# A change to a kernel

A Trainium2 kernel in raw Bass for eight cores. Each change is traced through the code before it is run; then its result is given, and at the end why.

## The inputs

From the reference program:

~~~python
D_MODEL = 2048
BATCH = 1
SEQ = 256
DEPTH = 1
MLA_HEADS = 8
MLA_NOPE = 128
MLA_ROPE = 64
MLA_QK = MLA_NOPE + MLA_ROPE
MLA_V = 128
MLA_Q_RANK = 768
MLA_KV_RANK = 512
MLA_WIDTH = MLA_HEADS * MLA_V
ROPE_THETA = 10000.0
Q_BLOCK = 128
MOBA_HEADS = 8
MOBA_HEAD_DIM = 128
MOBA_WIDTH = MOBA_HEADS * MOBA_HEAD_DIM
MOBA_BLOCK = 256
MOBA_TOPK = 3
MOBA_Q_CHUNK = 16
MIX_WIDTH = MLA_WIDTH + MOBA_WIDTH
IN_SPLITS = [MLA_Q_RANK, MLA_KV_RANK, MLA_ROPE, MOBA_WIDTH, MOBA_WIDTH, MOBA_WIDTH]
IN_COLS = sum(IN_SPLITS)
PEER_HEADS = 8
PEER_NKEYS = 128
PEER_EXPERTS = PEER_NKEYS * PEER_NKEYS
PEER_DKEY = 256
PEER_TOPK = 16
PEER_TOKEN_CHUNK = 128
EPS = 1e-6
NEG = -1e30
kernel_name = 'hymba_mla_moba_peer_layer'
_drawn_inputs = setup_inputs
def setup_inputs(seed: int = 0) -> dict:
    key = jax.random.key(seed)
    ks = jax.random.split(key, 22)
    L = DEPTH
    def nrm(k, shape, scale):
        return jax.random.normal(k, shape, jnp.float32) * scale
    def gain(k, shape):
        return 1.0 + 0.02 * jax.random.normal(k, shape, jnp.float32)
    return {
        'x': nrm(ks[0], (BATCH, SEQ, D_MODEL), 1.0),
        'c': nrm(ks[1], (BATCH, D_MODEL), 1.0),
        'w_ada': nrm(ks[2], (L, D_MODEL, 6 * D_MODEL), 0.5 * D_MODEL ** -0.5),
        'b_ada': nrm(ks[3], (L, 6 * D_MODEL), 0.01),
        'g_pre_mix': gain(ks[4], (L, D_MODEL)),
        'w_in': nrm(ks[5], (L, D_MODEL, IN_COLS), D_MODEL ** -0.5),
        'g_q_lat': gain(ks[6], (L, MLA_Q_RANK)),
        'w_uq': nrm(ks[7], (L, MLA_Q_RANK, MLA_HEADS * MLA_QK), MLA_Q_RANK ** -0.5),
        'g_kv_lat': gain(ks[8], (L, MLA_KV_RANK)),
        'w_ukv': nrm(ks[9], (L, MLA_KV_RANK, MLA_HEADS * (MLA_NOPE + MLA_V)), MLA_KV_RANK ** -0.5),
        'g_out_mla': gain(ks[10], (L, MLA_WIDTH)),
        'g_out_moba': gain(ks[11], (L, MOBA_WIDTH)),
        'w_out': nrm(ks[12], (L, MIX_WIDTH, D_MODEL), MIX_WIDTH ** -0.5),
        'g_post_mix': gain(ks[13], (L, D_MODEL)),
        'g_pre_ffn': gain(ks[14], (L, D_MODEL)),
        'w_peer_q': nrm(ks[15], (L, D_MODEL, PEER_HEADS * PEER_DKEY), D_MODEL ** -0.5),
        'sub_keys_1': nrm(ks[16], (L, PEER_HEADS, PEER_NKEYS, PEER_DKEY // 2), (PEER_DKEY // 2) ** -0.5),
        'sub_keys_2': nrm(ks[17], (L, PEER_HEADS, PEER_NKEYS, PEER_DKEY // 2), (PEER_DKEY // 2) ** -0.5),
        'u_experts': nrm(ks[18], (L, PEER_EXPERTS, D_MODEL), D_MODEL ** -0.5),
        'v_experts': nrm(ks[19], (L, PEER_EXPERTS, D_MODEL), (PEER_HEADS * PEER_TOPK) ** -0.5),
        'g_post_ffn': gain(ks[20], (L, D_MODEL)),
    }
def setup_inputs(seed=0):
    import zlib
    import numpy as np
    out = dict(_drawn_inputs(seed))
    spreads = {}
    factors = {'g_q_lat': 4.474, 'g_post_ffn': 8.0}
    for name, (base, spread) in spreads.items():
        noise = np.random.default_rng([zlib.crc32(name.encode()), seed]).standard_normal(out[name].shape)
        drawn = base * np.exp(spread * noise) if base else spread * noise
        out[name] = __import__('jax').numpy.asarray(drawn.astype(out[name].dtype))
    for name, factor in factors.items():
        out[name] = (out[name] * factor).astype(out[name].dtype)
    return out
~~~

## The kernel

This version passes the check below.

~~~python
from contextlib import ExitStack
import numpy as np
import concourse.bass as bass
from concourse import mybir
CORES = 8
P = 128
D = 2048
T = 256
OWN = T // CORES
KD = D // P
QR, KVR, ROPE, HD, MH = 768, 512, 64, 128, 8
KQ, KKV = QR // P, KVR // P
HW = MH * HD
NK, PH, PK = 128, 8, 16
EXPERTS = NK * NK
HS = P // OWN
LISTS = 2 * PH // HS
HR = PH // HS
CB = 512
CC = CB // P
EPS = 1e-6
BIG = -1e30
WRING = 4
RING = 4
SLOT = 2 * D
ROWS = 4
QUARTERS = 4
QC = KD // QUARTERS
QW = 2 * QC * P
QT = KD // 4
WT = KD // 2
G_GATE1, G_SHIFT2, G_SCALE2 = QUARTERS, QUARTERS + 1, QUARTERS + 2
ADA_TILES = QUARTERS * QT + 3 * WT
ADA_AT = (26, 28, 29, 31)
OUT_AFTER = {4: 33, 5: 35, 6: 36, 7: 37}
G2_RING = 3
BUFS = 3
F32 = mybir.dt.float32
BF16 = mybir.dt.bfloat16
U32 = mybir.dt.uint32
ACT = mybir.ActivationFunctionType
ALU = mybir.AluOpType
AX = mybir.AxisListType.X
C_ID, C_ROT, C_SUM, C_IOTA = 0, 128, 192, 320
C_SLOPE = 336
C_REL = C_SLOPE + 8
C_LOADED = C_REL + T
C_BIAS = (C_LOADED, C_LOADED + T, C_REL)
C_COS, C_SIN = C_LOADED + 2 * T, C_LOADED + 4 * T
C_PICK = C_SIN + 2 * T
R_GATE1, R_OM, R_SHIFT2, R_SCALE2, R_PF, R_GATE2, R_OF, R_ALL = range(8)
C_ALL = C_PICK + R_ALL * OWN
V_C, V_B, V_PM, V_Q, V_KV, V_ATT, V_ALL = 0, 16, 48, 64, 70, 74, 90
STREAM = (("p1", KD // 2, 2 * (KVR + ROPE + HW)), ("p2", KD, 2 * HW + QR), ("uq", KQ // 2, 2 * MH * (HD + ROPE)),
          ("uk", 1, MH * KVR), ("uv", 1, KKV * HW), ("out", KD // 2, SLOT), ("pq", KD // 2, SLOT),
          ("sub", 1, 2 * PH * NK), ("gate2", KD // 2 - G2_RING, SLOT))
FIRST, END, TILES = {}, {}, []
for _name, _count, _width in STREAM:
    FIRST[_name] = len(TILES)
    TILES += [(_name, _i, _width) for _i in range(_count)]
    END[_name] = len(TILES)
def ada_group(n):
    if n < QUARTERS * QT:
        return n // QT, n % QT, KD // QT, QW
    g, i = divmod(n - QUARTERS * QT, WT)
    return QUARTERS + g, i, KD // WT, D
def ada_done(n):
    g, i, rows, _ = ada_group(n)
    return KD * g + rows * (i + 1)
def places(core):
    return (core * OWN + np.arange(T)) % T
def turns(core):
    half = ROPE // 2
    inv = (np.float32(10000.0) ** (-np.arange(half, dtype=np.float32) / np.float32(half))).astype(np.float32)
    ang = (places(core).astype(np.float32)[:, None] * inv[None, :]).astype(np.float32)
    return np.ascontiguousarray(np.stack([np.tile(f(ang).T.astype(np.float32), (2, 1)) for f in (np.cos, np.sin)], 1))
def tables(core):
    t = np.zeros((P, C_LOADED), np.float32)
    t[:, C_ID:C_ID + P] = np.eye(P, dtype=np.float32)
    half = ROPE // 2
    for j in range(half):
        t[half + j, C_ROT + j] = -1.0
        t[j, C_ROT + half + j] = 1.0
    t[:, C_SUM:C_SUM + P] = np.tile(np.eye(OWN, dtype=np.float32), (HS, HS))
    t[:, C_IOTA:C_IOTA + PK] = np.arange(PK, dtype=np.float32)[None, :]
    for h in range(MH):
        g, j = h // HS, h % HS
        t[j * OWN:(j + 1) * OWN, C_SLOPE + g] = 2.0 ** (-(h + 1.0))
    q = core * OWN + np.arange(OWN)[:, None]
    t[:, C_REL:C_REL + T] = np.tile((places(core)[None, :] - q).astype(np.float32), (HS, 1))
    return t
def build(nc, args, out):
    base = -(-nc.sbuf_base // 64) * 64
    def at(name, off, shape, dt=F32):
        return nc.alloc_sbuf_tensor_at(name, shape, dt, offset=base + off)
    wring = at("wring", 0, [P, WRING, SLOT])
    ring = at("ring", 65536, [P, RING, SLOT])
    rows = at("rows", 65536, [P, 2 * ROWS, D])
    acc = at("acc", 131072, [P, 2, D])
    rest = at("rest", 131072, [P, CB])
    hbw = at("hbw", 131072 + 4096, [3 * OWN, D], BF16)
    z = 147456
    hT = at("hT", z, [P, KD, T])
    qT = at("qT", z, [P, CC, HS, OWN])
    sc = at("sc", z, [P, 4, T])
    uq_tm = at("uq_tm", z + 4096, [3 * OWN, CB])
    probT = at("probT", z + 4096, [P, 2, 4 * P])
    qa = at("qa", z + 8192, [P, KKV, MH * OWN])
    qa_tm = at("qa_tm", z + 12288, [P, 2, CB])
    ola = at("ola", z + 12288, [P, KKV, MH * OWN])
    stage = at("stage", z + 16384, [P, CB])
    t1 = at("t1", z, [P, CB])
    h2 = at("h2", z + 2048, [P, CB])
    h2T = at("h2T", z + 4096, [P, CC, HS, OWN])
    pqT = at("pqT", z + 6144, [P, CC, HS, OWN])
    wide = at("wide", z + 8192, [R_ALL, D])
    dump = [at("dump0", z, [P, D // 2]), at("dump1", z + 8192, [P, D // 2])]
    dots = at("dots", z + 4096, [P, OWN, 2])
    gelu = at("gelu", z + 4352, [P, OWN])
    gateT = at("gateT", z + 4480, [P, OWN])
    idx_f = at("idx_f", z + 4608, [P, OWN])
    idx = at("idx", z + 4736, [P, OWN], U32)
    z = 165888
    sqx = at("sqx", z, [P, KD, T])
    mkT = at("mkT", z, [P, MH, T])
    mv = at("mv", z + 8192, [P, 2, HW])
    kvT = at("kvT", z + 16384, [P, KKV, T])
    sel = at("sel", z, [3 * OWN, OWN, P], BF16)
    hb = at("hb", z + 8192, [P, 3, CB], BF16)
    csb = at("csb", z + 11264, [P, KD, OWN])
    rwork = at("rwork", z + 13312, [P, 1792])
    om = at("om", z + 13312, [P, CB])
    pf = at("pf", z + 15360, [P, CB])
    sc2 = at("sc2", z + 17408, [P, CB])
    kvtok = at("kvtok", z + 20480, [P, 2, KVR])
    kvsq = at("kvsq", z + 20480, [P, KKV, T])
    mixw = at("mixw", z + 20480, [P, OWN, OWN])
    z = 190464
    cst = at("cst", z, [P, C_ALL])
    z += 4 * C_ALL
    ones = at("ones", z, [P, P])
    vec = at("vec", z + 512, [P, 96])
    small = at("small", z + 896, [P, 128])
    rp = at("rp", z + 1408, [ROPE, 2 * T])
    x1 = at("x1", z + 3456, [P, CB])
    oT = at("oT", z + 5504, [P, 2 * MH, OWN])
    res = at("res", z + 5504, [P, CB])
    qn = at("qn", z + 7552, [P, CC, 2, OWN])
    rx = at("rx", z + 8576, [P, T])
    gg2 = at("gg2", z + 9728, [P, CB])
    ident, rot, iota = cst[:, C_ID:C_ID + P], cst[0:ROPE, C_ROT:C_ROT + ROPE], cst[:, C_IOTA:C_IOTA + PK]
    same = cst[:, C_SUM:C_SUM + P]
    cos, sin = cst[0:ROPE, C_COS:C_COS + 2 * T], cst[0:ROPE, C_SIN:C_SIN + 2 * T]
    mod = small[:, 0:32]
    cs = small[:, 32:48]
    sc1 = small[:, 48:64]
    peak, npeak = small[:, 64:68], small[:, 68:72]
    esum, erec = small[:, 72:76], small[:, 76:80]
    q_ss, o_ss, y_ss, n_ss, f_ss = (small[:, a:b] for a, b in ((80, 81), (82, 84), (84, 85), (85, 86), (86, 87)))
    q_r, o_r, y_r, n_r, f_r = (small[:, a:b] for a, b in ((88, 89), (90, 92), (92, 93), (93, 94), (94, 95)))
    S_Q, S_O, S_Y, S_N, S_F = 128, 130, 132, 133, 134
    rkv = rx[:, 0:T]
    keys = rwork[:, 0:512].rearrange("p (l n) -> p l n", l=LISTS)
    cand = rwork[:, 512:1024]
    top_v = rwork[:, 1024:1088].rearrange("p (l k) -> p l k", l=LISTS)
    top_i = rwork[:, 1088:1152].bitcast(U32).rearrange("p (l k) -> p l k", l=LISTS)
    top_f = rwork[:, 1152:1216].rearrange("p (l k) -> p l k", l=LISTS)
    pick_v = rwork[:, 1216:1248].rearrange("p (h k) -> p h k", h=HR)
    pick_s = rwork[:, 1248:1280].bitcast(U32).rearrange("p (h k) -> p h k", h=HR)
    slot_u = rwork[:, 1280:1344].bitcast(U32).rearrange("p (s h k) -> p s h k", s=2, h=HR)
    slot_f = rwork[:, 1344:1408].rearrange("p (s h k) -> p s h k", s=2, h=HR)
    half_id = rwork[:, 1408:1472].rearrange("p (s h k) -> p s h k", s=2, h=HR)
    expert = rwork[:, 1472:1504]
    gates = rwork[:, 1504:1536].rearrange("p (h k) -> p h k", h=HR)
    rsum = rwork[:, 1536:1544]
    with ExitStack() as ctx:
        ps = ctx.enter_context(nc.psum_tensor("ps", [P, 8, 512], F32))
        def sem(name):
            return ctx.enter_context(nc.semaphore(name))
        ld_vec, ld_x, ld_cst, ld_turn, ld_wide, st_out = map(sem, ("ld_vec", "ld_x", "ld_cst", "ld_turn", "ld_wide", "st_out"))
        own_in, own_mm, own_ev = map(sem, ("own_in", "own_mm", "own_ev"))
        w_full = [sem(f"w_full{q}") for q in range(WRING)]
        ada_full = [sem(f"ada_full{q}") for q in range(RING)]
        u_full = [sem(f"u_full{q}") for q in range(ROWS)]
        v_full = [sem(f"v_full{q}") for q in range(ROWS)]
        w_used, ada_used, ones_ok, c_exp, c_ok = map(sem, ("w_used", "ada_used", "ones_ok", "c_exp", "c_ok"))
        x_sq, x_mm, x_aff, x_root, xr_ok, h_ok = map(sem, ("x_sq", "x_mm", "x_aff", "x_root", "xr_ok", "h_ok"))
        mod_mm, mod_ok = sem("mod_mm"), sem("mod_ok")
        p1_ev, kv_sq, kv_mm, kv_aff, kv_root, kv_ok = map(sem, ("p1_ev", "kv_sq", "kv_mm", "kv_aff", "kv_root", "kv_ok"))
        q_sq, q_ev, q_mm, q_aff, q_root, q_ok, mv_ev = map(sem, ("q_sq", "q_ev", "q_mm", "q_aff", "q_root", "q_ok", "mv_ev"))
        mq_mm, mq_ev, ql_mm, ql_ev = map(sem, ("mq_mm", "mq_ev", "ql_mm", "ql_ev"))
        kt_mm, kt_ev, uq_tm_ev, ut_mm, uq_ev, rot_mm, rope_ok = map(sem, (
            "kt_mm", "kt_ev", "uq_tm_ev", "ut_mm", "uq_ev", "rot_mm", "rope_ok"))
        qa_tm_ev, qt_mm, qa_ev = map(sem, ("qa_tm_ev", "qt_mm", "qa_ev"))
        s_mm, s_peak, s_exp, s_prob, pt_mm, pt_ev = map(sem, ("s_mm", "s_peak", "s_exp", "s_prob", "pt_mm", "pt_ev"))
        ol_mm, ol_ev, o_sq, o_mm, o_aff, o_root, o_nrm, ot_mm, o_ok, sel_ok, csb_ok = map(sem, (
            "ol_mm", "ol_ev", "o_sq", "o_mm", "o_aff", "o_root", "o_nrm", "ot_mm", "o_ok", "sel_ok", "csb_ok"))
        wide_mm, wide_ev = sem("wide_mm"), sem("wide_ev")
        y_sq, y_mm, y_aff, y_root, x1_ok = map(sem, ("y_sq", "y_mm", "y_aff", "y_root", "x1_ok"))
        n_sq, n_mm, n_aff, n_root = map(sem, ("n_sq", "n_mm", "n_aff", "n_root"))
        h2_ok, h2t_mm, h2t_ev, hb_part, hb_rest = map(sem, ("h2_ok", "h2t_mm", "h2t_ev", "hb_part", "hb_rest"))
        pq_ev, pqt_mm, pqt_ev, key_ev, r_peak, r_exp, idx_ok = map(sem, (
            "pq_ev", "pqt_mm", "pqt_ev", "key_ev", "r_peak", "r_exp", "idx_ok"))
        g2_mm, g2_ok = sem("g2_mm"), sem("g2_ok")
        zero_ok, bc_mm, u_dot, mix_ok, v_mm = map(sem, ("zero_ok", "bc_mm", "u_dot", "mix_ok", "v_mm"))
        f_pre, f_sq, f_mm, f_aff, f_root, f_out = map(sem, ("f_pre", "f_sq", "f_mm", "f_aff", "f_root", "f_out"))
        hb_ld, gate_used = map(sem, ("hb_ld", "gate_used"))
        dve_chain, act_chain = sem("dve_chain"), sem("act_chain")
        block = ctx.enter_context(nc.Block())
        def w_tile(m):
            return wring[:, m % WRING, :]
        turn = cst[0:ROPE, C_COS:C_COS + 4 * T].rearrange("p (f s t) -> p f s t", f=2, s=2)
        def flat(tile):
            return tile.rearrange("p a b -> p (a b)")
        def per_chunk(cols, n=KD, t=OWN):
            return cols.unsqueeze(2).to_broadcast([P, n, t])
        def per_token(row, n=KD, t=OWN):
            return row.unsqueeze(1).to_broadcast([P, n, t])
        def block_rows(j):
            return slice(j * OWN, (j + 1) * OWN)
        @block.sync
        def _(sp):
            sp.dma_start(vec[:, 0:V_ALL], args["vec"]).then_inc(ld_vec, 16)
            sp.dma_start(flat(hT[:, :, :]), args["x_all"]).then_inc(ld_x, 16)
            sp.dma_start(cst[:, 0:C_LOADED], args["cst"]).then_inc(ld_cst, 16)
            sp.dma_start(turn[:, :, 1, :], args["turn"]).then_inc(ld_turn, 16)
            for m, (name, i, width) in enumerate(TILES):
                if m >= WRING:
                    sp.wait_ge(w_used, m - WRING + 1)
                if name == "out" and i in OUT_AFTER:
                    sp.wait_ge(ada_used, ada_done(OUT_AFTER[i]))
                i += G2_RING if name == "gate2" else 0
                sp.dma_start(w_tile(m)[:, 0:width], args[f"w_{name}"][i]).then_inc(w_full[m % WRING], 16)
            for b in range(2):
                half = slice(b * (CB // 2), (b + 1) * (CB // 2))
                sp.wait_ge(f_out, b + 1)
                sp.dma_start(out[:, half], res[:, half]).then_inc(st_out, 16)
            sp.wait_ge(st_out, 32)
        @block.gpsimd
        def _(pool):
            for n in range(ADA_TILES + G2_RING):
                if n >= RING:
                    pool.wait_ge(ada_used, ada_done(n - RING))
                src = args["w_ada"][n] if n < ADA_TILES else args["w_gate2"][n - ADA_TILES]
                pool.dma_start(ring[:, n % RING, :], src).then_inc(ada_full[n % RING], 16)
            def gather(table, t, row, full):
                pool.indirect_dma_start(rows[:, row, :], None, args[table],
                                        bass.IndirectOffsetOnAxis(ap=idx[:, t:t + 1], axis=0)).then_inc(full, 16)
            def gather_u(t):
                if t >= ROWS:
                    pool.wait_ge(u_dot, 2 * (t - ROWS + 1))
                gather("u_experts", t, t % ROWS, u_full[t % ROWS])
            def gather_v(t):
                if t >= ROWS:
                    pool.wait_ge(v_mm, t - ROWS + 1)
                gather("v_experts", t, ROWS + t % ROWS, v_full[t % ROWS])
            pool.wait_ge(gate_used, G2_RING)
            pool.wait_ge(idx_ok, 1)
            gather_u(0)
            gather_u(1)
            for t in range(OWN):
                gather_v(t)
                if t + 2 < OWN:
                    gather_u(t + 2)
        @block.tensor
        def _(pe):
            mm = nc.tensor.matmul
            def w_wait(m):
                pe.wait_ge(w_full[m % WRING], 16 * (m // WRING + 1))
            def mod_sum(g):
                pe.wait_ge(ada_used, KD * (g + 1))
                for m in range(2 * QC):
                    c0 = 2 * QC * g + m
                    last = mm(ps[:, 7, c0:c0 + 1], acc[:, g % 2, m * P:(m + 1) * P], ones[:, 0:1], start=True, stop=True)
                last.then_inc(mod_mm, 1)
            pe.wait_ge(ones_ok, 1)
            pe.wait_ge(x_sq, 1)
            for k in range(KD):
                last = mm(ps[:, 0, 0:T], ones[:, :], sqx[:, k, :], start=k == 0, stop=k == KD - 1)
            last.then_inc(x_mm, 1)
            pe.wait_ge(own_in, 1)
            pe.wait_ge(ld_cst, 16)
            for c in range(CC):
                last = nc.tensor.transpose(ps[:, 1, c * P:(c + 1) * P], stage[:, c * P:(c + 1) * P], ident)
            last.then_inc(own_mm, 1)
            pe.wait_ge(x_aff, 1)
            pe.wait_ge(own_ev, 1)
            for k in range(KD):
                m = FIRST["p1"] + k // 2
                if k % QC == 0:
                    mod_sum(k // QC)
                if k % 2 == 0:
                    w_wait(m)
                pe.wait_ge(h_ok, k + 1)
                w = w_tile(m)[:, (k % 2) * (KVR + ROPE + HW):]
                for b in range(KKV):
                    mm(ps[:, b // 2, (b % 2) * T:(b % 2 + 1) * T], w[:, b * P:(b + 1) * P], hT[:, k, 0:T],
                       start=k == 0 and b % 2 == 0, stop=k == KD - 1, skip_group_check=True)
                mm(ps[0:ROPE, 2, 0:T], w[:, KVR:KVR + ROPE], hT[:, k, 0:T], start=k == 0, stop=k == KD - 1)
                for b in range(MH):
                    c0 = KVR + ROPE + b * P
                    last = mm(ps[:, 3 + b // 2, (b % 2) * T:(b % 2 + 1) * T], w[:, c0:c0 + P], hT[:, k, 0:T],
                              start=k == 0 and b % 2 == 0, stop=k == KD - 1, skip_group_check=True)
                if k % 2:
                    last.then_inc(w_used, 1)
            for k in range(KD):
                m = FIRST["p2"] + k
                w_wait(m)
                for n in range(4):
                    t, c = n // 2, n % 2
                    if k == 0:
                        pe.wait_ge(p1_ev, n + 1)
                    mm(ps[:, n, :], hT[:, k, t * P:(t + 1) * P], w_tile(m)[:, c * 512:(c + 1) * 512],
                       start=k == 0, stop=k == KD - 1)
                if k == 0:
                    pe.wait_ge(p1_ev, 5)
                for j in range(HS):
                    n = min(CB, HW + QR - j * CB)
                    last = mm(ps[block_rows(j), 4, 0:n], hT[:, k, 0:OWN], w_tile(m)[:, HW + j * CB:HW + j * CB + n],
                              start=k == 0, stop=k == KD - 1)
                last.then_inc(w_used, 1)
                if k == KD // 2:
                    pe.wait_ge(kv_sq, 1)
                    for b in range(KKV):
                        last = mm(ps[:, 7, T:2 * T], ones[:, :], kvsq[:, b, :], start=b == 0, stop=b == KKV - 1)
                    last.then_inc(kv_mm, 1)
            def token_sum(col, n, parts, ready, done):
                pe.wait_ge(ready, 1)
                mm(ps[0:n, 7, col:col + parts.shape[1]], same[0:n, 0:n], parts[0:n], start=True, stop=True).then_inc(done, 1)
            def feature_major(bank, src, done, n=P):
                for c in range(CC):
                    last = nc.tensor.transpose(ps[:, bank, c * P:c * P + n], src[0:n, c * P:(c + 1) * P], ident[0:n, 0:n])
                last.then_inc(done, 1)
            token_sum(S_Q, 3 * OWN, q_ss, q_sq, q_mm)
            pe.wait_ge(q_ev, 1)
            pe.wait_ge(p1_ev, 7)
            for c in range(2):
                last = nc.tensor.transpose(ps[:, 5, c * P:(c + 1) * P], stage[:, c * P:(c + 1) * P], ident)
            last.then_inc(mq_mm, 1)
            pe.wait_ge(kv_ok, 1)
            pe.wait_ge(mv_ev, 4)
            for t in range(2):
                for b in range(KKV):
                    last = nc.tensor.transpose(ps[:, 2 + t, b * P:(b + 1) * P], kvT[:, b, t * P:(t + 1) * P], ident)
            last.then_inc(kt_mm, 1)
            pe.wait_ge(mq_ev, 1)
            for g in range(2):
                for j in range(HS):
                    last = mm(ps[block_rows(j), 6, g * T:(g + 1) * T], qT[:, g, j, :], mkT[:, g * HS + j, :],
                              start=True, stop=True)
            last.then_inc(s_mm, 1)
            pe.wait_ge(q_ok, 1)
            for c in (2, 3):
                last = nc.tensor.transpose(ps[:, 5, c * P:c * P + 3 * OWN], stage[0:3 * OWN, c * P:(c + 1) * P],
                                           ident[0:3 * OWN, 0:3 * OWN])
            last.then_inc(ql_mm, 1)
            pe.wait_ge(ql_ev, 1)
            for k in range(KQ):
                m = FIRST["uq"] + k // 2
                if k % 2 == 0:
                    w_wait(m)
                for j in range(3):
                    c0 = (k % 2) * MH * (HD + ROPE) + j * CB
                    last = mm(ps[block_rows(j), 4, :], qT[:, 2 + k // 3, k % 3, :], w_tile(m)[:, c0:c0 + CB],
                              start=k == 0, stop=k == KQ - 1)
                if k % 2:
                    last.then_inc(w_used, 1)
            pe.wait_ge(uq_tm_ev, 1)
            r0 = 2 * OWN
            for c in range(CC):
                nc.tensor.transpose(ps[:, 5, c * r0:(c + 1) * r0], uq_tm[0:r0, c * P:(c + 1) * P], ident[0:r0, 0:r0])
            for h in range(MH):
                last = nc.tensor.transpose(ps[0:ROPE, 5, T + h * OWN:T + (h + 1) * OWN],
                                           uq_tm[r0:r0 + OWN, h * ROPE:(h + 1) * ROPE], ident[r0:r0 + OWN, r0:r0 + OWN])
            last.then_inc(ut_mm, 1)
            pe.wait_ge(uq_ev, 1)
            mm(ps[0:ROPE, 4, :], rot, rp[:, :], start=True, stop=True).then_inc(rot_mm, 1)
            pe.wait_ge(uq_ev, 2)
            m = FIRST["uk"]
            w_wait(m)
            for h in range(MH):
                g, j = h // HS, h % HS
                last = mm(ps[block_rows(j), g, :], qn[:, h % CC, h // CC, :], w_tile(m)[:, h * KVR:(h + 1) * KVR],
                          start=True, stop=True)
            last.then_inc(w_used, 1)
            def probs_t(g0):
                for b in range(2):
                    for g in (g0, g0 + 1):
                        last = nc.tensor.transpose(ps[:, 5 + b, g * P:(g + 1) * P], sc[:, g, b * P:(b + 1) * P], ident)
                last.then_inc(pt_mm, 1)
            pe.wait_ge(s_prob, 1)
            probs_t(2)
            pe.wait_ge(qa_tm_ev, 2)
            pe.wait_ge(kt_ev, 2)
            for b in range(KKV):
                for g in range(2):
                    c0 = (b % 2) * T + g * P
                    last = nc.tensor.transpose(ps[:, 2 + b // 2, c0:c0 + P], qa_tm[:, g, b * P:(b + 1) * P], ident)
            last.then_inc(qt_mm, 1)
            pe.wait_ge(qa_ev, 2)
            pe.wait_ge(rope_ok, 1)
            for g in range(2):
                for b in range(KKV):
                    mm(ps[:, 4, g * T:(g + 1) * T], qa[:, b, g * P:(g + 1) * P], kvT[:, b, :], start=b == 0, stop=False)
                last = mm(ps[:, 4, g * T:(g + 1) * T], rp[:, g * P:(g + 1) * P], rp[:, T:2 * T], start=False, stop=True)
            last.then_inc(s_mm, 1)
            pe.wait_ge(pt_ev, 1)
            for g in range(2):
                for b in range(2):
                    for j in range(HS):
                        h = g * HS + j
                        mm(ps[block_rows(j), 2, (2 + g) * P:(3 + g) * P], probT[:, b, 2 * P + h * OWN:2 * P + (h + 1) * OWN],
                           mv[:, b, h * HD:(h + 1) * HD], start=b == 0, stop=b == 1)
            pe.wait_ge(s_prob, 2)
            probs_t(0)
            pe.wait_ge(pt_ev, 2)
            for b in range(KKV):
                for t in range(2):
                    last = mm(ps[:, b // 2, (b % 2) * T:(b % 2 + 1) * T], kvtok[:, t, b * P:(b + 1) * P], probT[:, t, 0:T],
                              start=t == 0, stop=t == 1)
            last.then_inc(ol_mm, 1)
            pe.wait_ge(ol_ev, 2)
            m = FIRST["uv"]
            w_wait(m)
            for g in range(2):
                for b in range(KKV):
                    for j in range(HS):
                        h = g * HS + j
                        last = mm(ps[block_rows(j), 2, g * P:(g + 1) * P], ola[:, b, h * OWN:(h + 1) * OWN],
                                  w_tile(m)[:, b * HW + h * HD:b * HW + (h + 1) * HD], start=b == 0, stop=b == KKV - 1)
            last.then_inc(w_used, 1)
            token_sum(S_O, P, o_ss, o_sq, o_mm)
            pe.wait_ge(o_nrm, 1)
            feature_major(3, stage, ot_mm)
            def own_product(name, bank, chunk):
                for k in range(KD):
                    m = FIRST[name] + k // 2
                    if k % 2 == 0:
                        w_wait(m)
                    for j in range(HS):
                        c0 = (k % 2) * D + j * CB
                        last = mm(ps[block_rows(j), bank, :], chunk(k), w_tile(m)[:, c0:c0 + CB],
                                  start=k == 0, stop=k == KD - 1)
                    if k % 2:
                        last.then_inc(w_used, 1)
            def repeated(bank, r, start=True, stop=True):
                for j in range(HS):
                    last = mm(ps[block_rows(j), bank, :], cst[0:R_ALL, C_PICK + r * OWN:C_PICK + (r + 1) * OWN],
                              wide[:, j * CB:(j + 1) * CB], start=start, stop=stop)
                return last
            def mod_wide(g, bank, r):
                pe.wait_ge(ada_used, KD * (g + 1))
                for j in range(HS):
                    mm(ps[block_rows(j), bank, :], ones[:, 0:OWN], acc[:, g % 2, j * CB:(j + 1) * CB], start=True, stop=False)
                repeated(bank, r, start=False).then_inc(mod_mm, 1)
            pe.wait_ge(ld_wide, 16)
            mod_wide(G_GATE1, 0, R_GATE1)
            pe.wait_ge(o_ok, 1)
            own_product("out", 4, lambda k: oT[:, k, :])
            for bank, r in ((5, R_OM), (6, R_PF), (3, R_OF)):
                repeated(bank, r).then_inc(wide_mm, 1)
            token_sum(S_Y, P, y_ss, y_sq, y_mm)
            mod_wide(G_SHIFT2, 1, R_SHIFT2)
            token_sum(S_N, P, n_ss, n_sq, n_mm)
            mod_wide(G_SCALE2, 2, R_SCALE2)
            pe.wait_ge(wide_ev, 3)
            pe.wait_ge(h2_ok, 1)
            feature_major(3, h2, h2t_mm)
            pe.wait_ge(h2t_ev, 1)
            own_product("pq", 4, lambda k: h2T[:, k % CC, k // CC, :])
            pe.wait_ge(pq_ev, 1)
            feature_major(5, stage, pqt_mm)
            pe.wait_ge(pqt_ev, 1)
            m = FIRST["sub"]
            w_wait(m)
            for c in range(CC):
                for j in range(HS):
                    n = j * LISTS + c
                    last = mm(ps[block_rows(j), 1, c * NK:(c + 1) * NK], pqT[:, c, j, :], w_tile(m)[:, n * NK:(n + 1) * NK],
                              start=True, stop=True)
            last.then_inc(w_used, 1)
            def broadcast(i):
                t, hf, bank = i // 2, i % 2, 1 + 2 * (i % BUFS)
                if i >= BUFS:
                    pe.wait_ge(u_dot, i - BUFS + 1)
                for n in range(2):
                    c0 = hf * (D // 2) + n * CB
                    last = mm(ps[:, bank + n, :], sel[:, t, :], hbw[:, c0:c0 + CB], start=True, stop=True)
                last.then_inc(bc_mm, 1)
            pe.wait_ge(csb_ok, 1)
            repeated(7, R_GATE2, stop=False)
            for i in range(KD // 2):
                n, m = ADA_TILES + i, FIRST["gate2"] + i - G2_RING
                if i < G2_RING:
                    pe.wait_ge(ada_full[n % RING], 16 * (n // RING + 1))
                    w = ring[:, n % RING, :]
                else:
                    w_wait(m)
                    w = w_tile(m)
                for k in (2 * i, 2 * i + 1):
                    for j in range(HS):
                        c0 = (k % 2) * D + j * CB
                        last = mm(ps[block_rows(j), 7, :], csb[:, k, :], w[:, c0:c0 + CB], start=False, stop=k == KD - 1)
                last.then_inc(gate_used if i < G2_RING else g2_mm if i == KD // 2 - 1 else w_used, 1)
                if i == G2_RING - 1:
                    pe.wait_ge(sel_ok, 1)
                    pe.wait_ge(hb_ld, 16 * 3 * HS)
                    pe.wait_ge(key_ev, 1)
                    for b in range(BUFS):
                        broadcast(b)
            for t in range(OWN):
                for i in (2 * t + BUFS, 2 * t + BUFS + 1):
                    if i < 2 * OWN:
                        broadcast(i)
                pe.wait_ge(v_full[t % ROWS], 16 * (t // ROWS + 1))
                pe.wait_ge(mix_ok, t + 1)
                for j in range(HS):
                    last = mm(ps[block_rows(j), 0, :], mixw[:, t, :], rows[:, ROWS + t % ROWS, j * CB:(j + 1) * CB],
                              start=t == 0, stop=t == OWN - 1)
                last.then_inc(v_mm, 1)
            pe.wait_ge(g2_ok, 1)
            token_sum(S_F, P, f_ss, f_sq, f_mm)
        @block.scalar
        def _(act):
            fn = nc.scalar.activation
            chain = [0]
            def link(ins):
                chain[0] += 1
                ins.then_inc(act_chain, 1)
                act.wait_ge(act_chain, chain[0])
            act.wait_ge(ld_vec, 16)
            fn(cs, vec[:, V_C:V_C + KD], ACT.Exp, scale=-1.0).then_inc(c_exp, 1)
            act.wait_ge(ld_x, 16)
            fn(flat(sqx[:, :, :]), flat(hT[:, :, :]), ACT.Square).then_inc(x_sq, 1)
            fn(stage[:, :].rearrange("p (c j t) -> p c j t", c=CC, j=HS),
               hT[:, :, 0:OWN].rearrange("p (j c) t -> p c j t", c=CC), ACT.Copy).then_inc(own_in, 1)
            act.wait_ge(x_aff, 1)
            fn(rx[:, :], rx[:, :], ACT.Sqrt).then_inc(x_root, 1)
            act.wait_ge(own_mm, 1)
            fn(x1[:, :], ps[:, 1, :], ACT.Copy).then_inc(own_ev, 1)
            act.wait_ge(xr_ok, 1)
            for k in range(KD):
                g, kk = divmod(k, QC)
                if kk == 0:
                    act.wait_ge(mod_ok, g + 1)
                c0 = 2 * QC * g + kk
                fn(hT[:, k, :], hT[:, k, :], ACT.Identity, bias=mod[:, c0:c0 + 1],
                   scale=sc1[:, k:k + 1]).then_inc(h_ok, 1)
            act.wait_ge(w_used, END["p1"])
            for b in range(2):
                fn(flat(kvT[:, 2 * b:2 * b + 2, :]), ps[:, b, :], ACT.Copy).then_inc(p1_ev, 1)
            fn(rp[:, T:2 * T], ps[0:ROPE, 2, 0:T], ACT.Copy).then_inc(p1_ev, 1)
            for b in range(4):
                fn(flat(mkT[:, 2 * b:2 * b + 2, :]), ps[:, 3 + b, :], ACT.Copy).then_inc(p1_ev, 1)
            act.wait_ge(p1_ev, 2)
            fn(flat(kvsq[:, :, :]), flat(kvT[:, :, :]), ACT.Square).then_inc(kv_sq, 1)
            act.wait_ge(kv_aff, 1)
            fn(rkv, rkv, ACT.Sqrt).then_inc(kv_root, 1)
            act.wait_ge(w_used, END["p2"])
            fn(stage[0:3 * OWN, 2 * P:CB], ps[0:3 * OWN, 4, 2 * P:CB], ACT.Square, accum_out=q_ss[0:3 * OWN]).then_inc(q_sq, 1)
            fn(stage[:, 0:2 * P], ps[:, 4, 0:2 * P], ACT.Copy).then_inc(q_ev, 1)
            act.wait_ge(q_aff, 1)
            fn(q_r[0:3 * OWN], q_r[0:3 * OWN], ACT.Sqrt).then_inc(q_root, 1)
            act.wait_ge(mq_mm, 1)
            fn(qT[:, 0:2, :, :].rearrange("p c j t -> p (c j t)"), ps[:, 5, 0:2 * P], ACT.Copy).then_inc(mq_ev, 1)
            for n in range(4):
                fn(mv[:, n // 2, (n % 2) * 512:(n % 2 + 1) * 512], ps[:, n, :], ACT.Copy).then_inc(mv_ev, 1)
            def exps(n, g0):
                act.wait_ge(s_peak, n)
                for g in (g0, g0 + 1):
                    last = fn(sc[:, g, :], sc[:, g, :], ACT.Exp, bias=npeak[:, g:g + 1], accum_out=esum[:, g:g + 1])
                last.then_inc(s_exp, 1)
            def probs_out(n, g0):
                act.wait_ge(pt_mm, n)
                fn(probT[:, :, g0 * P:(g0 + 2) * P], ps[:, 5:7, g0 * P:(g0 + 2) * P], ACT.Copy).then_inc(pt_ev, 1)
            act.wait_ge(kt_mm, 1)
            for t in range(2):
                fn(kvtok[:, t, :], ps[:, 2 + t, :], ACT.Copy).then_inc(kt_ev, 1)
            exps(1, 2)
            act.wait_ge(w_used, END["uq"])
            fn(uq_tm[:, :], ps[0:3 * OWN, 4, :], ACT.Copy).then_inc(uq_tm_ev, 1)
            act.wait_ge(ut_mm, 1)
            fn(rp[:, 0:T], ps[0:ROPE, 5, T:2 * T], ACT.Copy).then_inc(uq_ev, 1)
            fn(qn[:, :, :, :].rearrange("p c j t -> p (c j t)"), ps[:, 5, 0:T], ACT.Copy).then_inc(uq_ev, 1)
            act.wait_ge(w_used, END["uk"])
            for g in range(2):
                fn(qa_tm[:, g, :], ps[:, g, :], ACT.Copy).then_inc(qa_tm_ev, 1)
            probs_out(1, 2)
            act.wait_ge(qt_mm, 1)
            for b in range(2):
                fn(flat(qa[:, 2 * b:2 * b + 2, :]), ps[:, 2 + b, :], ACT.Copy).then_inc(qa_ev, 1)
            exps(2, 0)
            probs_out(2, 0)
            act.wait_ge(ol_mm, 1)
            for b in range(2):
                fn(flat(ola[:, 2 * b:2 * b + 2, :]), ps[:, b, :], ACT.Copy).then_inc(ol_ev, 1)
            act.wait_ge(w_used, END["uv"])
            act.dma_start(wide[:, :], args["wide"]).then_inc(ld_wide, 16)
            for g in range(2):
                last = fn(stage[:, g * T:(g + 1) * T], ps[:, 2, g * T:(g + 1) * T], ACT.Square, accum_out=o_ss[:, g:g + 1])
            last.then_inc(o_sq, 1)
            act.wait_ge(o_aff, 1)
            fn(o_r, o_r, ACT.Sqrt).then_inc(o_root, 1)
            act.wait_ge(w_used, END["out"])
            fn(stage[:, :], ps[:, 4, :], ACT.Square, accum_out=y_ss).then_inc(y_sq, 1)
            for n, (dst, bank) in enumerate(((om, 5), (pf, 6), (gg2, 3))):
                act.wait_ge(wide_mm, n + 1)
                fn(dst[:, :], ps[:, bank, :], ACT.Copy).then_inc(wide_ev, 1)
            act.wait_ge(y_aff, 1)
            fn(y_r, y_r, ACT.Sqrt).then_inc(y_root, 1)
            act.wait_ge(x1_ok, 1)
            fn(stage[:, :], x1[:, :], ACT.Square, accum_out=n_ss).then_inc(n_sq, 1)
            act.wait_ge(n_aff, 1)
            fn(n_r, n_r, ACT.Sqrt).then_inc(n_root, 1)
            act.wait_ge(h2t_mm, 1)
            fn(h2T[:, :, :, :].rearrange("p c j t -> p (c j t)"), ps[:, 3, :], ACT.Copy).then_inc(h2t_ev, 1)
            fn(hb[:, 0, :], h2[:, :], ACT.Copy).then_inc(hb_part, 1)
            for part in (1, 2):
                act.wait_ge(hb_rest, part)
                fn(hb[:, part, :], rest[:, :], ACT.Copy).then_inc(hb_part, 1)
            act.wait_ge(hb_part, 3)
            for part in range(3):
                for j in range(HS):
                    act.dma_start(hbw[block_rows(part), j * CB:(j + 1) * CB], hb[block_rows(j), part, :]).then_inc(hb_ld, 16)
            act.wait_ge(w_used, END["pq"])
            fn(stage[:, :], ps[:, 4, :], ACT.Copy).then_inc(pq_ev, 1)
            act.wait_ge(pqt_mm, 1)
            fn(pqT[:, :, :, :].rearrange("p c j t -> p (c j t)"), ps[:, 5, :], ACT.Copy).then_inc(pqt_ev, 1)
            act.wait_ge(w_used, END["sub"])
            fn(rwork[:, 0:512], ps[:, 1, :], ACT.Copy).then_inc(key_ev, 1)
            act.wait_ge(r_peak, 1)
            fn(gates, gates, ACT.Exp).then_inc(r_exp, 1)
            act.wait_ge(idx_ok, 1)
            act.wait_ge(zero_ok, 1)
            for t in range(OWN):
                act.wait_ge(u_dot, 2 * t + 2)
                link(fn(gelu[:, t:t + 1], dots[:, t, 0:1], ACT.Gelu, bias=dots[:, t, 1:2]))
                fn(mixw[:, t, t:t + 1], gelu[:, t:t + 1], ACT.Copy, scale=gateT[:, t:t + 1]).then_inc(mix_ok, 1)
            act.wait_ge(f_pre, 1)
            fn(f_r, f_r, ACT.Sqrt)
            act.wait_ge(v_mm, OWN)
            fn(stage[:, :], ps[:, 0, :], ACT.Square, accum_out=f_ss).then_inc(f_sq, 1)
            act.wait_ge(f_aff, 1)
            fn(f_r, f_r, ACT.Sqrt).then_inc(f_root, 1)
        @block.vector
        def _(dve):
            tt, ts, stt = nc.vector.tensor_tensor, nc.vector.tensor_scalar, nc.vector.scalar_tensor_tensor
            copy, rsum_of, recip = nc.vector.tensor_copy, nc.vector.reduce_sum, nc.vector.reciprocal
            chain = [0]
            def link(ins):
                chain[0] += 1
                ins.then_inc(dve_chain, 1)
                dve.wait_ge(dve_chain, chain[0])
            def mean_eps(dst, src, n):
                return ts(dst, src, 1.0 / n, EPS, ALU.mult, ALU.add)
            def ada(lo, hi):
                for n in range(lo, hi):
                    g, i, per_tile, cols = ada_group(n)
                    dve.wait_ge(ada_full[n % RING], 16 * (n // RING + 1))
                    if i == 0 and g >= 2:
                        dve.wait_ge(mod_mm, g - 1)
                    for kk in range(per_tile):
                        k = per_tile * i + kk
                        src, a = ring[:, n % RING, kk * cols:(kk + 1) * cols], acc[:, g % 2, 0:cols]
                        if k == 0:
                            ins = ts(a, src, cs[:, 0:1], None, ALU.mult)
                        else:
                            dve.wait_ge(ada_used, KD * g + k)
                            ins = stt(a, src, cs[:, k:k + 1], a, ALU.mult, ALU.add)
                        ins.then_inc(ada_used, 1)
            def mod_out(g):
                dve.wait_ge(mod_mm, g + 1)
                a, b = 2 * QC * g, 2 * QC * (g + 1)
                link(tt(mod[:, a:b], ps[:, 7, a:b], vec[:, V_B + a:V_B + b], ALU.add))
                stt(sc1[:, g * QC:(g + 1) * QC], mod[:, a + QC:b], 1.0, vec[:, V_PM + g * QC:V_PM + (g + 1) * QC],
                    ALU.add, ALU.mult).then_inc(mod_ok, 1)
            def rms_inverse(r, col, n, summed, affine, root):
                rows_, cols = r.shape
                dve.wait_ge(summed, 1)
                mean_eps(r, ps[0:rows_, 7, col:col + cols], n).then_inc(affine, 1)
                dve.wait_ge(root, 1)
                link(recip(r, r))
            nc.vector.memset(ones[:, :], 1.0).then_inc(ones_ok, 1)
            dve.wait_ge(c_exp, 1)
            link(ts(cs, cs, 1.0, None, ALU.add))
            link(recip(cs, cs))
            tt(cs, cs, vec[:, V_C:V_C + KD], ALU.mult).then_inc(c_ok, 1)
            dve.wait_ge(c_ok, 1)
            ada(0, 2)
            dve.wait_ge(x_mm, 1)
            mean_eps(rx[:, :], ps[:, 0, 0:T], D).then_inc(x_aff, 1)
            dve.wait_ge(x_root, 1)
            link(recip(rx[:, :], rx[:, :]))
            dve.wait_ge(own_in, 1)
            tt(hT[:, :, :], hT[:, :, :], per_token(rx[:, :], KD, T), ALU.mult).then_inc(xr_ok, 1)
            ada(2, QT)
            mod_out(0)
            for g in range(1, QUARTERS):
                ada(g * QT + (g > 1), (g + 1) * QT + 1)
                mod_out(g)
            ada(QUARTERS * QT + 1, ADA_AT[0])
            dve.wait_ge(ld_cst, 16)
            rel, mask, near = cst[:, C_REL:C_REL + T], cst[:, C_BIAS[0]:C_BIAS[0] + T], cst[:, C_BIAS[1]:C_BIAS[1] + T]
            link(ts(mask, rel, 0.0, BIG, ALU.is_gt, ALU.mult))
            link(stt(near, rel, cst[:, C_SLOPE:C_SLOPE + 1], mask, ALU.mult, ALU.add))
            stt(rel, rel, cst[:, C_SLOPE + 1:C_SLOPE + 2], mask, ALU.mult, ALU.add)
            copy(cst[0:R_ALL, C_PICK:C_PICK + R_ALL * OWN].rearrange("p (r t) -> p r t", r=R_ALL),
                 cst[0:R_ALL, C_ID:C_ID + R_ALL].unsqueeze(2).to_broadcast([R_ALL, R_ALL, OWN]))
            dve.wait_ge(ld_turn, 16)
            for f in range(2):
                ins = copy(turn[:, f, 0, :].rearrange("p (h t) -> p h t", h=MH),
                           turn[:, f, 1, 0:OWN].unsqueeze(1).to_broadcast([ROPE, MH, OWN]))
            link(ins)
            dve.wait_ge(kv_mm, 1)
            mean_eps(rkv, ps[:, 7, T:2 * T], KVR).then_inc(kv_aff, 1)
            dve.wait_ge(kv_root, 1)
            link(recip(rkv, rkv))
            for b in range(KKV):
                ins = stt(kvT[:, b, :], kvT[:, b, :], vec[:, V_KV + b:V_KV + b + 1], rkv, ALU.mult, ALU.mult)
            ins.then_inc(kv_ok, 1)
            ada(ADA_AT[0], ADA_AT[1])
            def biased(n, bank, g0, table, scale):
                dve.wait_ge(s_mm, n)
                for g in range(2):
                    c0 = C_BIAS[table[g]]
                    ins = stt(sc[:, g0 + g, :], ps[:, bank, g * T:(g + 1) * T], scale, cst[:, c0:c0 + T], ALU.mult, ALU.add)
                link(ins)
                link(nc.vector.reduce_max(peak[:, g0:g0 + 2], sc[:, g0:g0 + 2, :], AX))
                ts(npeak[:, g0:g0 + 2], peak[:, g0:g0 + 2], -1.0, None, ALU.mult).then_inc(s_peak, 1)
            def probs(n, g0):
                dve.wait_ge(s_exp, n)
                link(recip(erec[:, g0:g0 + 2], esum[:, g0:g0 + 2]))
                for g in (g0, g0 + 1):
                    ins = ts(sc[:, g, :], sc[:, g, :], erec[:, g:g + 1], None, ALU.mult)
                ins.then_inc(s_prob, 1)
            rms_inverse(q_r[0:3 * OWN], S_Q, QR, q_mm, q_aff, q_root)
            ts(stage[0:3 * OWN, 2 * P:CB], ps[0:3 * OWN, 4, 2 * P:CB], q_r[0:3 * OWN], None, ALU.mult).then_inc(q_ok, 1)
            biased(1, 6, 2, (1, 2), HD ** -0.5)
            dve.wait_ge(ql_mm, 1)
            for c in range(2):
                ins = tt(qT[:, 2 + c, 0:3, :], ps[:, 5, (2 + c) * P:(2 + c) * P + 3 * OWN].rearrange("p (j t) -> p j t", j=3),
                         per_chunk(vec[:, V_Q + 3 * c:V_Q + 3 * c + 3], 3), ALU.mult)
            ins.then_inc(ql_ev, 1)
            probs(1, 2)
            ada(ADA_AT[1], ADA_AT[2])
            dve.wait_ge(rot_mm, 1)
            turned = flat(sc[0:ROPE, 0:2, :])
            tt(turned, ps[0:ROPE, 4, :], sin, ALU.mult)
            link(tt(rp[:, :], rp[:, :], cos, ALU.mult))
            tt(rp[:, :], rp[:, :], turned, ALU.add).then_inc(rope_ok, 1)
            biased(2, 4, 0, (0, 0), (HD + ROPE) ** -0.5)
            probs(2, 0)
            ada(ADA_AT[2], ADA_AT[3])
            rms_inverse(o_r, S_O, HW, o_mm, o_aff, o_root)
            for g in range(2):
                ins = ts(stage[:, g * T:(g + 1) * T], ps[:, 2, g * T:(g + 1) * T], o_r[:, g:g + 1], None, ALU.mult)
            ins.then_inc(o_nrm, 1)
            dve.wait_ge(ot_mm, 1)
            tt(oT[:, :, :], ps[:, 3, :].rearrange("p (k t) -> p k t", k=KD), per_chunk(vec[:, V_ATT:V_ATT + KD]), ALU.mult
               ).then_inc(o_ok, 1)
            copy(sel[:, :, :], same[0:3 * OWN, 0:OWN].unsqueeze(2).to_broadcast([3 * OWN, OWN, P])).then_inc(sel_ok, 1)
            copy(csb[:, :, :], per_chunk(cs)).then_inc(csb_ok, 1)
            nc.vector.memset(mixw[:, :, :], 0.0).then_inc(zero_ok, 1)
            ada(ADA_AT[3], ADA_TILES)
            dve.wait_ge(mod_mm, 1 + G_GATE1)
            dve.wait_ge(wide_ev, 1)
            link(tt(om[:, :], ps[:, 0, :], om[:, :], ALU.mult))
            tt(t1[:, :], ps[:, 4, :], om[:, :], ALU.mult)
            rms_inverse(y_r, S_Y, D, y_mm, y_aff, y_root)
            dve.wait_ge(own_ev, 1)
            stt(x1[:, :], t1[:, :], y_r, x1[:, :], ALU.mult, ALU.add).then_inc(x1_ok, 1)
            rms_inverse(n_r, S_N, D, n_mm, n_aff, n_root)
            dve.wait_ge(mod_mm, 1 + G_SCALE2)
            dve.wait_ge(wide_ev, 2)
            link(stt(sc2[:, :], ps[:, 2, :], 1.0, pf[:, :], ALU.add, ALU.mult))
            link(stt(h2[:, :], x1[:, :], n_r, sc2[:, :], ALU.mult, ALU.mult))
            tt(h2[:, :], h2[:, :], ps[:, 1, :], ALU.add).then_inc(h2_ok, 1)
            dve.wait_ge(hb_part, 1)
            tt(rest[:, :], h2[:, :], hb[:, 0, :], ALU.subtract).then_inc(hb_rest, 1)
            dve.wait_ge(hb_part, 2)
            tt(rest[:, :], rest[:, :], hb[:, 1, :], ALU.subtract).then_inc(hb_rest, 1)
            def top16(n, vals, out_v, out_i):
                for h in range(n):
                    ins = nc.vector.max(out_v[:, h, 0:8], vals(h))
                link(ins)
                for h in range(n):
                    ins = nc.vector.max_index(out_i[:, h, 0:8], out_v[:, h, 0:8], vals(h))
                link(ins)
                for h in range(n):
                    ins = nc.vector.match_replace(vals(h), out_v[:, h, 0:8], vals(h), -3.4e38)
                link(ins)
                for h in range(n):
                    ins = nc.vector.max(out_v[:, h, 8:16], vals(h))
                link(ins)
                for h in range(n):
                    ins = nc.vector.max_index(out_i[:, h, 8:16], out_v[:, h, 8:16], vals(h))
                link(ins)
            dve.wait_ge(key_ev, 1)
            top16(LISTS, lambda n: keys[:, n, :], top_v, top_i)
            copy(top_f, top_i)
            cand4 = cand.rearrange("p (h a b) -> p h a b", h=HR, a=PK)
            full = [P, HR, PK, PK]
            tv = top_v.rearrange("p (h s) k -> p h s k", s=2)
            tf = top_f.rearrange("p (h s) k -> p h s k", s=2)
            link(tt(cand4, tv[:, :, 0, :].unsqueeze(3).to_broadcast(full),
                    tv[:, :, 1, :].unsqueeze(2).to_broadcast(full), ALU.add))
            top16(HR, lambda h: cand[:, h * PK * PK:(h + 1) * PK * PK], pick_v, pick_s)
            tt(gates, pick_v, pick_v[:, :, 0:1].to_broadcast([P, HR, PK]), ALU.subtract).then_inc(r_peak, 1)
            ts(slot_u[:, 0], pick_s, 4, None, ALU.logical_shift_right)
            link(ts(slot_u[:, 1], pick_s, PK - 1, None, ALU.bitwise_and))
            link(copy(slot_f, slot_u))
            for s in range(2):
                link(tt(cand4, slot_f[:, s].unsqueeze(3).to_broadcast(full),
                        iota.unsqueeze(1).unsqueeze(1).to_broadcast(full), ALU.is_equal))
                link(tt(cand4, cand4, tf[:, :, s, :].unsqueeze(2).to_broadcast(full), ALU.mult))
                link(rsum_of(half_id[:, s], cand4, AX))
            link(stt(expert, half_id[:, 0].rearrange("p h k -> p (h k)"), float(NK),
                     half_id[:, 1].rearrange("p h k -> p (h k)"), ALU.mult, ALU.add))
            link(nc.vector.transpose(idx_f[:, :], expert))
            copy(idx[:, :], idx_f[:, :])
            dve.wait_ge(r_exp, 1)
            link(rsum_of(rsum[:, 0:HR], gates, AX))
            link(recip(rsum[:, 2:2 + HR], rsum[:, 0:HR]))
            link(tt(gates, gates, rsum[:, 2:2 + HR].unsqueeze(2).to_broadcast([P, HR, PK]), ALU.mult))
            nc.vector.transpose(gateT[:, :], gates.rearrange("p h k -> p (h k)")).then_inc(idx_ok, 1)
            for t in range(OWN):
                dve.wait_ge(u_full[t % ROWS], 16 * (t // ROWS + 1))
                for hf in range(2):
                    i = 2 * t + hf
                    bank = 1 + 2 * (i % BUFS)
                    dve.wait_ge(bc_mm, i + 1)
                    if i >= 2:
                        dve.wait_ge(u_dot, i - 1)
                    stt(dump[hf][:, :], rows[:, t % ROWS, hf * (D // 2):(hf + 1) * (D // 2)], 1.0, flat(ps[:, bank:bank + 2, :]),
                        ALU.mult, ALU.mult, accum_out=dots[:, t, hf:hf + 1]).then_inc(u_dot, 1)
                if t == 2:
                    dve.wait_ge(g2_mm, 1)
                    dve.wait_ge(wide_ev, 3)
                    tt(gg2[:, :], ps[:, 7, :], gg2[:, :], ALU.mult).then_inc(g2_ok, 1)
            dve.wait_ge(g2_ok, 1)
            nc.vector.memset(f_r, 1.0).then_inc(f_pre, 1)
            dve.wait_ge(f_sq, 1)
            tt(gg2[:, :], ps[:, 0, :], gg2[:, :], ALU.mult)
            rms_inverse(f_r, S_F, D, f_mm, f_aff, f_root)
            for b in range(2):
                half = slice(b * (CB // 2), (b + 1) * (CB // 2))
                stt(res[:, half], gg2[:, half], f_r, x1[:, half], ALU.mult, ALU.add).then_inc(f_out, 1)
def row_tiles(w, per_tile):
    n = w.shape[1]
    return np.ascontiguousarray(w.reshape(-1, per_tile, P, n).transpose(0, 2, 1, 3).reshape(-1, P, per_tile * n))
def columns(v):
    return np.asarray(v).reshape(-1, P).T
def feature_major(x):
    return x.T.reshape(KD, P, -1).transpose(1, 0, 2)
def kernel(**inputs):
    import concourse.bacc as bacc
    from concourse.bass_utils import run_bass_kernel_spmd
    a = {n: np.asarray(v) for n, v in inputs.items()}
    x = a["x"][0]
    w_ada = a["w_ada"][0].reshape(D, 6, D)
    b_ada = a["b_ada"][0].reshape(6, D)
    quarters = [np.s_[g * QC * P:(g + 1) * QC * P] for g in range(QUARTERS)]
    ada = [np.concatenate([w_ada[:, 0, s], w_ada[:, 1, s]], 1) for s in quarters] + [w_ada[:, n] for n in range(2, 6)]
    bias = [np.concatenate([b_ada[0, s], b_ada[1, s]]) for s in quarters] + [b_ada[n] for n in range(2, 6)]
    w_in = a["w_in"][0]
    o_kv, o_mq = QR, QR + KVR + ROPE
    q_lat, kv_rope = w_in[:, 0:QR], w_in[:, o_kv:o_mq]
    mq, mk, mvw = (w_in[:, o_mq + n * HW:o_mq + (n + 1) * HW] for n in range(3))
    uq = a["w_uq"][0].reshape(QR, MH, HD + ROPE)
    ukv = a["w_ukv"][0].reshape(KVR, MH, 2 * HD)
    sub = np.stack([a["sub_keys_1"][0], a["sub_keys_2"][0]], 1)
    mq_h, q_k = mq.reshape(D, 2, HS, HD), q_lat.reshape(D, 2, 3, P)
    queries = np.concatenate([c for j in range(HS) for c in (
        mq_h[:, 0, j], mq_h[:, 1, j], *((q_k[:, 0, j], q_k[:, 1, j]) if j < 3 else ()))], 1)
    wide = {R_GATE1: bias[4], R_OM: a["g_post_mix"][0], R_SHIFT2: bias[5], R_SCALE2: bias[6], R_PF: a["g_pre_ffn"][0],
            R_GATE2: bias[7], R_OF: a["g_post_ffn"][0]}
    shared = {
        "vec": np.ascontiguousarray(np.concatenate([columns(v) for v in (
            a["c"], np.concatenate(bias[:QUARTERS]), a["g_pre_mix"], a["g_q_lat"], a["g_kv_lat"], a["g_out_mla"],
            a["g_out_moba"])], 1)),
        "wide": np.stack([wide[r] for r in range(R_ALL)]),
        "w_ada": np.concatenate([row_tiles(w, 4) for w in ada[:QUARTERS]] + [row_tiles(w, 2) for w in ada[QUARTERS:-1]]),
        "w_gate2": row_tiles(ada[-1], 2),
        "w_p1": row_tiles(np.concatenate([kv_rope, mk], 1), 2),
        "w_p2": row_tiles(np.concatenate([mvw, queries], 1), 1),
        "w_uq": row_tiles(np.concatenate([uq[:, :, :HD].reshape(QR, -1), uq[:, :, HD:].reshape(QR, -1)], 1), 2),
        "w_uk": np.ascontiguousarray(ukv[:, :, :HD].transpose(2, 1, 0).reshape(1, P, -1)),
        "w_uv": row_tiles(ukv[:, :, HD:].reshape(KVR, -1), KKV),
        "w_out": row_tiles(a["w_out"][0], 2),
        "w_pq": row_tiles(a["w_peer_q"][0], 2),
        "w_sub": np.ascontiguousarray(sub.reshape(2 * PH, NK, P).transpose(2, 0, 1).reshape(1, P, -1)),
        "u_experts": np.ascontiguousarray(a["u_experts"][0]),
        "v_experts": np.ascontiguousarray(a["v_experts"][0]),
    }
    maps = []
    for core in range(CORES):
        maps.append({**shared, "cst": tables(core), "turn": turns(core),
                     "x_all": np.ascontiguousarray(feature_major(x[places(core)]).reshape(P, -1))})
    nc = bacc.Bacc("TRN2", target_bir_lowering=False, num_devices=1)
    args = {n: nc.dram_tensor(n, v.shape, F32, kind="ExternalInput").ap() for n, v in maps[0].items()}
    out = nc.dram_tensor("out", (P, CB), F32, kind="ExternalOutput").ap()
    build(nc, args, out)
    r = run_bass_kernel_spmd(nc, maps, core_ids=list(range(CORES)))
    parts = [r.results[core]["out"].reshape(HS, OWN, CB).transpose(1, 0, 2).reshape(OWN, D) for core in range(CORES)]
    return np.concatenate(parts, 0).reshape(1, T, D)
~~~

## The check

Each version is built for the chip and then run in the instruction-level simulator with its race detector on. The run must end, and the outputs must be finite and agree with the reference within bounds. A version can fail by a data race, a semaphore race, a deadlock, NaN or inf, wrong values, a read of memory that it has not written, or a refusal by the build. The simulator fills memory that was never written with NaN and refuses most reads of bytes that still belong to an earlier tile.

## Change 1, to the kernel above

~~~diff
--- before.py
+++ after.py
@@ -31,8 +31,8 @@
 WT = KD // 2
 G_GATE1, G_SHIFT2, G_SCALE2 = QUARTERS, QUARTERS + 1, QUARTERS + 2
 ADA_TILES = QUARTERS * QT + 3 * WT
-ADA_AT = (26, 28, 29, 31)
-OUT_AFTER = {4: 33, 5: 35, 6: 36, 7: 37}
+ADA_AT = (31, 33, 34, 36)
+OUT_AFTER = {4: 36, 5: 37, 6: 38, 7: 39}
 G2_RING = 3
 BUFS = 3
 F32 = mybir.dt.float32
~~~

### Trace

1. The diff, hunk by hunk.
   - `ADA_AT` goes from `(26, 28, 29, 31)` to `(31, 33, 34, 36)`. It moves where VectorE splits its adaLN tiles among other work. This touches `ring`, `acc`, `ada_full`, `ada_used` and the wait on `mod_mm`.
   - `OUT_AFTER` goes from tiles 33, 35, 36, 37 to 36, 37, 38, 39. It alters thresholds of SP's `ada_used` waits for `out` tiles 4 to 7.

2. Tile numbering. `QT` = 4, `WT` = 8, and `ADA_TILES` = 4*4 + 3*8 = 40. From `ada_group`, tiles 0-15 are groups 0-3, tiles 16-23 group 4 (gate1), 24-31 group 5 (shift2), 32-39 group 6 (scale2). `acc[:, g % 2]` gives slot 0 to groups 4 and 6, and slot 1 to group 5. Each group adds 16 to `ada_used`.

3. `OUT_AFTER`. `ada_done(36)` = 16*6 + 2*5 = 106, and `ada_done(39)` = 112, the total over 40 tiles. So each threshold is attainable if VectorE finishes all tiles. Could `out` starve the work that produces them? The last tiles run in `ada(ADA_AT[3], ADA_TILES)`, after `o_ok`. They need group 4's sum, which TensorE issues before `own_product("out", ...)`. No tile of `out` stands in that path, so by itself this hunk closes.

4. First moved call: `ada(QUARTERS * QT + 1, ADA_AT[0])` is now tiles 17 to 30. At n = 24, `i == 0 and g >= 2` gives `dve.wait_ge(mod_mm, 4)`, met by `mod_sum(3)` at k = 12 of the p1 loop. The `h_ok` waits ahead of it need `mod_ok` from `mod_out(0)` to `mod_out(2)`, which VectorE has already run. Slot 1 is safe to overwrite, since the wait covers group 3's read. The later tiles have no `mod_mm` wait. Ring refills wait on `ada_done(n - RING)`. This closes; `ada_used` stands at 94 after tile 30.

5. Second moved call: `ada(ADA_AT[0], ADA_AT[1])` is tiles 31 and 32; formerly 26 and 27. Tile 31 is group 5, i = 7: no `mod_mm` wait, `ada_used` reaches 96. Tile 32 is group 6, i = 0, so VectorE meets `dve.wait_ge(mod_mm, g - 1)`, that is `mod_mm >= 5`. Who supplies the fifth increment? The four `mod_sum` calls give 4. The fifth is `repeated(bank, r, start=False).then_inc(mod_mm, 1)` in `mod_wide(G_GATE1, 0, R_GATE1)`, which TensorE issues only after `token_sum(S_O, ...)`, `pe.wait_ge(o_nrm, 1)` and the `ld_wide` wait.

6. Can TensorE get there while VectorE waits? The next VectorE statement after this call, `rms_inverse(q_r[0:3 * OWN], S_Q, ...)`, is what increments `q_aff`. ScalarE does `q_sq`, `q_ev`, then `act.wait_ge(q_aff, 1)` and stops. Its `mv_ev` increments come after that wait. TensorE issues `token_sum(S_Q, ...)` and the `mq_mm` transposes, passes `kv_ok` (VectorE set it just before the ada call), and stops at `pe.wait_ge(mv_ev, 4)`. Further on it would need `q_ok`, `s_prob` and `o_nrm`, all VectorE's as well.

7. The cycle: VectorE waits for `mod_mm` = 5 from TensorE; TensorE waits for `mv_ev` from ScalarE; ScalarE waits for `q_aff` from VectorE. Another queue cannot break it, since no other engine increments these semaphores. The Trainium skill's overview says each engine has its own instruction stream and they synchronize only through semaphores, so VectorE's later `rms_inverse` cannot run past its own unmet wait.

8. Pool and SP beside it. Pool has fetched tile 35 (`ada_done(31)` = 96) and waits for `ada_done(32)` = 98 before tile 36. SP waits on `w_used` once the ring of four fills. Both wait on the stalled engines. The old split kept tile 32 in `ada(31, 40)`, after `o_ok`; by then TensorE had passed the `o_nrm` wait and could issue the gate1 sum on its own.

9. Earlier faults? Up to the stall, the moved accesses are tiles 26 to 31 into `acc` slot 1 and ring slots, each under `ada_full`, `ada_used` chaining and the n = 24 wait. Reading `ring` early changes no reader, and group 5's TensorE read comes much later. No race or unwritten read is met first.

10. Forecast: the `OUT_AFTER` hunk is harmless alone, and the `ADA_AT` hunk puts tile 32 before work that its own wait depends on. The cycle holds on every schedule, so the run should hang at VectorE's `mod_mm >= 5`, with nothing written to `out`.

Verdict before the run: it deadlocks (chance of passing: 2 in 100).

### Result

The version deadlocked.

~~~text
DeadlockException: Deadlock detected!
simulate(): machine quiescent with 64 timeline(s) still parked — deadlock:
  core 0 I-1007: parked on SemWait { wait: SyncWait { sync_type: semaphore, id: 150, ant_name: Some("mv_ev"), wait_mode: sem_ge_imm, wait_value: Some(4), wait_reg: None }, receive_overhead_ns: 29 }
  core 0 I-161: parked on SemWait { wait: SyncWait { sync_type: semaphore, id: 125, ant_name: Some("w_used"), wait_mode: sem_ge_imm, wait_value: Some(25), wait_reg: None }, receive_overhead_ns: 0 }
  core 0 I-1904: parked on SemWait { wait: SyncWait { sync_type: semaphore, id: 147, ant_name: Some("q_aff"), wait_mode: sem_ge_imm, wait_value: Some(1), wait_reg: None }, receive_overhead_ns: 8 }
~~~

## Trying a fix

Steps 5 to 7 found it: I-1007 waits for `mv_ev` 4 and I-1904 for `q_aff` 1. Of 64 timelines three are printed; VectorE's wait at tile 32 is likely among the rest. Tile 32 must follow `o_ok`, so the last three `ADA_AT` bounds may not exceed 32.

~~~diff
--- before.py
+++ after.py
@@ -32,5 +32,5 @@
 G_GATE1, G_SHIFT2, G_SCALE2 = QUARTERS, QUARTERS + 1, QUARTERS + 2
 ADA_TILES = QUARTERS * QT + 3 * WT
-ADA_AT = (31, 33, 34, 36)
+ADA_AT = (31, 32, 32, 32)
 OUT_AFTER = {4: 36, 5: 37, 6: 38, 7: 39}
 G2_RING = 3
~~~

Tile 31 alone fills the second call, the next two are empty, and tiles 32 to 39 follow `o_ok`, when TensorE can issue the gate1 sum by itself. Every tile is still taken once, so `ada_used` reaches 112 and the kept `OUT_AFTER` thresholds, 106 to 112, are met without any `out` tile. The remaining risk is a second fault in the earlier tiles 26 to 31 or those later `out` loads; both traced clean. Chance of passing: 95 in 100.

The patched version passed the check.

The run confirms that the version with tile 32 in the last call and the new `OUT_AFTER` passes; it was not run on a chip. The patch cures the fault and gives up only tiles 32 to 35 early. "Tile 32 must follow `o_ok`" is too strong: after `o_nrm` is enough, so an `ada` call between `o_nrm` and `ot_mm` is another place. VectorE's parked wait was a guess at left-out lines; the code bears it out.

## Why change 1 failed

The rule comes from the code: a wait on an in-order engine may not precede work on that engine which its increment needs. Before the change the last boundary, 31, left the first tile of group 6 to the call after `o_ok`, when nothing more from VectorE stood before the gate1 sum. A chip would hang too; the Trainium skill's page "Debugging Trainium Hangs" names an unsatisfiable set of semaphore waits as a usual cause.

The trace in hindsight. Step 5 decided it, and steps 6 and 7 closed the cycle; the printed waits bear out step 6, and the `w_used` >= 25 wait fits step 8 on SP. Recounted: 94 after tile 30, 96 after tile 31, 106 for `ada_done(36)`, 112 for `ada_done(39)`, and 98 for Pool's wait before tile 36. Step 3's finding on `OUT_AFTER` agrees with the pass, since the patched version keeps that hunk, but the hunk was not run alone. No second fault showed.

To carry over. When a change moves split points of in-order work on one engine, find each tile whose index triggers an extra wait and check that the increment it needs does not depend on work issued later on that engine.
